# A change to a kernel

A Trainium2 kernel in Tile for eight cores. Each change is traced through the code before it is run; then its result is given, and at the end why.

## The inputs

From the reference program:

~~~python
D_MODEL = 2048
BATCH = 1
SEQ = 2048
DEPTH = 1
D_MIX = D_MODEL
W_POOL = D_MIX // 2
W_LRU = D_MIX - W_POOL
POOL_WINDOWS = (2, 4, 8, 16)
N_POOL_GROUPS = len(POOL_WINDOWS)
POOL_GROUP = W_POOL // N_POOL_GROUPS
N_LRU_HEADS = 4
LRU_HEAD = W_LRU // N_LRU_HEADS
N_DIR = 2
CONV_WIDTH = 4
LRU_C = 8.0
EPS = 1e-6
kernel_name = "bidir_hybrid_pool_rglru_block"
_first_inputs = setup_float32
_narrow_inputs = setup_float32
~~~

The reference program's inputs, by name, type and shape, before any split over the cores:

~~~text
x: bfloat16 [1, 2048, 2048]
c: bfloat16 [1, 2048]
norm_g: bfloat16 [1, 2048]
w_ada: bfloat16 [1, 2048, 6144]
b_ada: bfloat16 [1, 6144]
w_in: bfloat16 [1, 2048, 4096]
b_in: bfloat16 [1, 4096]
w_pool: bfloat16 [1, 4, 256, 256]
b_pool: bfloat16 [1, 4, 256]
pool_scale: bfloat16 [1, 1024]
conv_w: bfloat16 [1, 4, 1024]
conv_b: bfloat16 [1, 1024]
w_gate: bfloat16 [1, 2, 4, 256, 512]
b_gate: bfloat16 [1, 2, 4, 512]
lru_lambda: bfloat16 [1, 2, 1024]
out_norm_pool_g: bfloat16 [1, 1024]
out_norm_lru_g: bfloat16 [1, 1024]
w_out: bfloat16 [1, 2048, 2048]
b_out: bfloat16 [1, 2048]
final_norm_g: bfloat16 [2048]
~~~

## The kernel

This version passes the check below.

~~~python
import numpy as np
import ml_dtypes
from concourse import mybir, bass
from concourse.replica_groups import get_dma_mask_from_physical, logical_to_physical_core_id
from concourse.libnrt import PhysicalAddress
Q = ("core_b", "hbm")
AF = mybir.ActivationFunctionType
ALU = mybir.AluOpType
AX = mybir.AxisListType
BF = mybir.dt.bfloat16
F32 = mybir.dt.float32
NB = 416
LAG = 2
def input_shard_spec():
    return {
        "w_out": (None, None, Q),
        "b_out": (None, Q),
        "final_norm_g": (Q,),
        "conv_w": (None, None, Q),
        "conv_b": (None, Q),
        "w_pool": (None, Q, None, None),
        "b_pool": (None, Q, None),
        "pool_scale": (None, Q),
        "w_gate": (None, None, Q, None, None),
        "b_gate": (None, None, Q, None),
        "lru_lambda": (None, None, Q),
        "out_norm_pool_g": (None, Q),
        "out_norm_lru_g": (None, Q),
    }
def band_tables():
    S = 2048
    tab = np.zeros((8, 128, NB), np.float32)
    for pid in range(8):
        th, q = pid // 4, pid % 4
        w = (2, 4, 8, 16)[q]
        lo, hi = w // 2, w - w // 2 - 1
        def coef(s, t):
            a, b = max(t - lo, 0), min(t + hi, S - 1)
            v = 1.0 / (b - a + 1) if a <= s <= b else 0.0
            return v - (1.0 if s == t else 0.0)
        base = th * 1024
        for slot, j in ((0, 0), (1, 3), (2, 7)):
            for d in range(128):
                t = base + j * 128 + d
                for s in range(max(0, d - 16), min(128, d + 17)):
                    tab[pid, s, slot * 128 + d] = coef(base + j * 128 + s, t)
        for d in range(8):
            t = base + 3 * 128 + d
            for s in range(112, 128):
                tab[pid, s, 384 + d] = coef(base + 2 * 128 + s, t)
            t = base + 3 * 128 + 120 + d
            for s in range(16):
                tab[pid, s, 392 + d] = coef(base + 4 * 128 + s, t)
        if th == 1:
            for d in range(8):
                for s in range(8):
                    tab[pid, s, 400 + d] = coef(base - 8 + s, base + d)
        else:
            for d in range(8):
                for s in range(8):
                    tab[pid, 8 + s, 408 + d] = coef(base + 1024 + s, base + 1016 + d)
    return tab.astype(ml_dtypes.bfloat16)
def mask_tables():
    m = np.zeros((8, 128, 34), np.float32)
    for pid in range(8):
        th, q = pid // 4, pid % 4
        m[pid, :, 0] = 1.0 if th == 1 else 0.0
        m[pid, :, 1] = 1.0 if th == 0 else 0.0
        part = (1 - th) * 4 + q
        v = np.zeros((8, 4), np.float32)
        if th == 1:
            v[part, 0:2] = 1.0
        else:
            v[part, 2:4] = 1.0
        m[pid, :, 2:] = v.reshape(-1)[None, :]
    return m
def kernel(tc, ins, outs):
    nc = tc.nc
    V, A, P, T, S = nc.vector, nc.scalar, nc.gpsimd, nc.tensor, nc.sync
    G8 = [list(range(8))]
    out = outs[0]
    x, w_in, w_ada = ins["x"], ins["w_in"], ins["w_ada"]
    ident_d = nc.inline_tensor(np.eye(128, dtype=ml_dtypes.bfloat16), name="ident_d")
    band_d = nc.inline_tensor(band_tables(), name="band_d")
    mask_d = nc.inline_tensor(mask_tables(), name="mask_d")
    pS = S.partition_id()
    thS, qS = pS // 4, pS & 3
    pP = P.partition_id()
    qP = pP & 3
    pV = V.partition_id()
    thV = pV // 4
    with tc.sbuf_pool(name="main", bufs=1) as mp, tc.psum_pool(name="psum", bufs=8) as pp:
        used = [0]
        def at(name, shape, dt, off=None):
            n = int(np.prod(shape[1:])) * (4 if dt == F32 else 2)
            if off is None:
                off = used[0]
                used[0] = off + (n + 31) // 32 * 32
            return mp.tile(shape, dt, name=name, offset=off)
        def psum(shape=(128, 512), dt=F32):
            return pp.tile(list(shape), dt, name="ps", tag="ps")
        big = at("big", [128, 16448], F32)
        RECV = big[:].rearrange("p (j r f) -> p j r f", j=8, r=8)
        hT = big[:, 0:8192].bitcast(BF).rearrange("p (k t) -> p k t", k=16)
        w_ul = big[:, 8192:10240].bitcast(BF).rearrange("p (k t) -> p k t", k=16)
        w_up = big[:, 10240:12288].bitcast(BF).rearrange("p (k t) -> p k t", k=16)
        w_g = big[:, 12288:16384].bitcast(BF).rearrange("p (k t) -> p k t", k=16)
        a_all = big[:, 8192:12288].rearrange("p (k t) -> p k t", k=4)
        B0 = used[0]
        xt = [at("x%d" % j, [128, 2048], BF) for j in range(8)]
        trs = [at("tr%d" % j, [128, 1024], F32, off=B0 + j * 4096) for j in range(2)]
        tis = [at("ti%d" % j, [128, 1024], BF, off=B0 + 8192 + j * 2048) for j in range(2)]
        a2s = [at("a2%d" % j, [128, 1024], BF, off=B0 + 12288 + j * 2048) for j in range(2)]
        tns = [at("tn%d" % j, [128, 1024], BF, off=B0 + 16384 + j * 2048) for j in range(2)]
        used[0] = B0
        YP = [at("YP%d" % h, [128, 4, 516], F32) for h in range(2)]
        YL = [at("YL%d" % h, [128, 4, 516], F32) for h in range(2)]
        C0 = used[0]
        wada_s = at("wada_s", [128, 16, 512], BF)
        wada_g = at("wada_g", [128, 16, 512], BF, off=C0)
        bx = at("bx", [128, 4, 1024], BF, off=C0)
        vv = at("vv", [128, 4, 1024], BF, off=C0 + 8192)
        hh = at("hh", [128, 4, 1024], BF)
        D0 = used[0]
        w_o = at("w_o", [128, 16, 512], BF)
        xs = [at("xs%d" % j, [128, 2048], BF, off=D0 + j * 4096) for j in range(2)]
        sqj = at("sqj", [128, 2048], BF, off=D0 + 8192)
        xh = at("xh", [16, 2048], BF, off=D0 + 12288)
        wgate = at("wgate", [128, 2, 2, 512], BF)
        wpool = at("wpool", [128, 2, 256], BF)
        ident = at("ident", [128, 128], BF)
        ones = at("ones", [128, 128], BF)
        band = at("band", [128, NB], BF)
        mask = at("mask", [128, 34], F32)
        Vc = at("Vc", [16, 128], BF)
        V1 = at("V1", [68, 128], BF)
        cT = at("cT", [128, 16], F32)
        V2 = at("V2", [36, 128], BF)
        v1T = at("v1T", [128, 68], F32)
        v2T = at("v2T", [128, 36], F32)
        th_c = at("th_c", [128, 16], F32)
        cact = at("cact", [128, 16], BF)
        modl = at("modl", [128, 4], F32)
        MOD = at("MOD", [128, 8, 4], F32)
        gs = at("gs", [128, 16], F32)
        shc = at("shc", [128, 16], BF)
        car = at("car", [128, 2], F32)
        CAR = at("CAR", [128, 8, 2], F32)
        epst = at("epst", [128, 1], F32)
        hv = at("hv", [128, 36], F32)
        bU = at("bU", [128, 2], F32)
        bG = at("bG", [128, 4], F32)
        hG = at("hG", [128, 4], F32)
        kk = at("kk", [128, 24], F32)
        ssx = [at("ssx%d" % j, [128, 1], F32) for j in range(9)]
        rx = [at("rx%d" % j, [128, 1], F32) for j in range(9)]
        mh = at("mh", [128, 16], F32)
        rr = [at("rr%d" % j, [128, 4], F32) for j in range(4)]
        rq = [at("rq%d" % j, [128, 4], F32) for j in range(4)]
        gcol = at("gcol", [128, 4], F32)
        ghi = at("ghi", [128, 4], BF)
        glo = at("glo", [128, 4], F32)
        gate_bc = at("gate_bc", [128, 512], F32)
        gb_bc = at("gb_bc", [128, 512], F32)
        fg_bc = at("fg_bc", [128, 512], BF)
        bo_bc = at("bo_bc", [128, 512], BF)
        hTh = at("hTh", [128, 16, 16], BF)
        U0 = used[0]
        ulru = at("ulru", [128, 2, 1032], BF)
        uc = at("uc", [128, 2, 1024], BF)
        upool = at("upool", [128, 8, 256], BF)
        y2p = at("y2p", [128, 2, 1024], BF, off=used[0] - 4096)
        uhalo = at("uhalo", [16, 256], BF)
        uht = at("uht", [128, 2, 16], BF)
        pooled = at("pooled", [128, 2, 1024], BF)
        yl = at("yl", [128, 2, 1024], BF, off=used[0] - 4096)
        yp = at("yp", [128, 2, 1024], BF)
        y2l = at("y2l", [128, 2, 1024], BF, off=used[0] - 4096)
        payP = [at("payP%d" % h, [128, 516], F32) for h in range(2)]
        payL = [at("payL%d" % h, [128, 516], F32) for h in range(2)]
        zts = [at("zt%d" % h, [128, 512], BF) for h in range(3)]
        yzs = [at("yz%d" % h, [128, 512], BF) for h in range(3)]
        caccs = [at("cacc%d" % h, [128, 512], F32) for h in range(2)]
        dg = at("dg", [128, 8, 128], BF)
        O0 = U0
        t1s = [at("t1_%d" % i, [128, 512], F32, off=O0 + i * 2048) for i in range(2)]
        xbs = [at("xb_%d" % i, [128, 512], F32, off=O0 + 4096 + i * 2048) for i in range(2)]
        xos = [at("xo_%d" % i, [128, 512], BF, off=O0 + 8192 + i * 1024) for i in range(2)]
        pays = [at("po_%d" % i, [128, 257], F32, off=O0 + 8192 + 2048 + i * 1056) for i in range(2)]
        sjunk = at("sjunk", [128, 512], BF, off=O0 + 8192 + 2048 + 2112)
        fss = at("fss", [128, 32], F32)
        E = mybir.EngineType
        order = tc.manual_schedule(engines={E.PE, E.DVE, E.Activation, E.Pool, E.SP})
        order.__enter__()
        rows = lambda ap: ap.rearrange("(k p) -> k p", p=128)
        def ld_win(dst, c0, off, halves=2):
            for h in range(halves):
                k = 16 // halves
                S.dma_start(
                    out=dst[:, h * k:(h + 1) * k, c0:c0 + 256],
                    in_=w_in[0, h * k * 128:(h + 1) * k * 128, bass.ds(qS * 256 + off, 256)].rearrange("(k p) n -> p k n", p=128),
                )
        def ld_x(j):
            S.dma_start(out=xt[j][:], in_=x[0, bass.ds(thS * 1024 + j * 128, 128), :])
        A.dma_start(out=Vc[:], in_=rows(ins["c"][0]))
        A.dma_start(out=ident[:], in_=ident_d[:, :])
        A.dma_start(out=V1[0:16, :], in_=rows(ins["norm_g"][0]))
        A.dma_start(out=V1[16:64, :], in_=rows(ins["b_ada"][0]))
        A.dma_start(out=V1[64:68, :], in_=ins["lru_lambda"][0].rearrange("n (k p) -> (n k) p", p=128))
        ld_x(0)
        ld_x(1)
        for s in range(2):
            S.dma_start(
                out=wada_s[:, :, s * 256:(s + 1) * 256],
                in_=w_ada[0, :, bass.ds(pS * 256 + s * 2048, 256)].rearrange("(k p) n -> p k n", p=128),
            )
        P.dma_start(out=mask[:], in_=mask_d[bass.ds(pP, 1)].rearrange("o p n -> p (o n)"))
        P.dma_start(out=V2[20:28, :], in_=ins["b_gate"][0, :, 0].rearrange("n (k p) -> (n k) p", p=128))
        P.dma_start(out=V2[28:32, :], in_=rows(ins["b_ada"][0, bass.ds(qP * 512 + 4096, 512)]))
        P.dma_start(out=V2[6:8, :], in_=rows(ins["b_pool"][0, 0]))
        P.dma_start(out=V2[8:10, :], in_=rows(ins["pool_scale"][0]))
        P.dma_start(out=V2[32:34, :], in_=rows(ins["out_norm_pool_g"][0]))
        P.dma_start(out=V2[34:36, :], in_=rows(ins["out_norm_lru_g"][0]))
        P.dma_start(out=band[:], in_=band_d[bass.ds(pP, 1)].rearrange("o p n -> p (o n)"))
        ld_win(w_ul, 0, 1024)
        S.dma_start(out=V2[12:20, :], in_=ins["conv_w"][0].rearrange("t (k p) -> (t k) p", p=128))
        S.dma_start(out=V2[10:12, :], in_=rows(ins["conv_b"][0]))
        for i in range(3):
            S.dma_start(out=V2[2 * i:2 * i + 2, :], in_=rows(ins["b_in"][0, bass.ds(qS * 256 + 1024 * (i + 1), 256)]))
        ld_x(2)
        V.memset(mh[:], -0.5)
        V.memset(epst[:], 1e-6)
        V.memset(big[:, 16384:16448], 0.0)
        V.memset(ones[:], 1.0)
        def stat(j, src, rows, vec=False):
            if vec:
                V.scalar_tensor_tensor(out=sqj[0:rows, :], in0=src, scalar=1.0, in1=src, op0=ALU.mult, op1=ALU.mult, accum_out=ssx[j][0:rows, :])
            else:
                A.activation(sqj[0:rows, :], src, AF.Square, accum_out=ssx[j][0:rows, :])
        def stat2(j, rows):
            V.tensor_scalar(ssx[j][0:rows, :], ssx[j][0:rows, :], 1.0 / 2048, 1e-6, op0=ALU.mult, op1=ALU.add)
            P.tensor_tensor(rx[j][0:rows, :], ssx[j][0:rows, :], mh[0:rows, 0:1], op=ALU.pow)
        def pre(j):
            V.tensor_scalar(xs[j % 2][:], xt[j][:], rx[j][:], None, op0=ALU.mult)
        def x_T(ch, K4):
            pt = psum((128, 4, 256), BF)
            for jj in range(2):
                for k in range(4):
                    K = K4 * 4 + k
                    T.transpose(pt[:, k, jj * 128:(jj + 1) * 128], xs[jj][:, K * 128:(K + 1) * 128], ident[:])
            o = hT[:, K4 * 4:K4 * 4 + 4, ch * 256:(ch + 1) * 256]
            if K4 % 2 == 1:
                A.activation(o, pt[:], AF.Copy)
            else:
                V.tensor_copy(o, pt[:])
        def x_chunk(ch):
            for K4 in range(4):
                x_T(ch, K4)
        def u_lru_cols(src, c0, n):
            pu = psum()
            for m in range(2):
                for K in range(16):
                    T.matmul(pu[:, m * n:(m + 1) * n], lhsT=w_ul[:, K, m * 128:(m + 1) * 128], rhs=src[:, K, c0:c0 + n], start=(K == 0), stop=(K == 15))
            return pu
        def u_pool(j, ev=True):
            pu = psum()
            for jj in range(2):
                for K in range(16):
                    T.matmul(pu[:, jj * 256:(jj + 1) * 256], lhsT=hT[:, K, (j + jj) * 128:(j + jj + 1) * 128], rhs=w_up[:, K, :], start=(K == 0), stop=(K == 15))
            if ev:
                A.activation(upool[:, j:j + 2, :].rearrange("p j c -> p (j c)"), pu[:], AF.Copy)
            return pu
        def conv(a, b):
            for m in range(2):
                ct = caccs[m][:, 0:b - a]
                V.tensor_scalar(ct, ulru[:, m, a:b], hv[:, 12 + m:13 + m], hv[:, 10 + m:11 + m], op0=ALU.mult, op1=ALU.add)
                for k in range(1, 4):
                    V.scalar_tensor_tensor(out=(uc[:, m, a:b] if k == 3 else ct), in0=ulru[:, m, a + k:b + k], scalar=hv[:, 12 + k * 2 + m:13 + k * 2 + m], in1=ct, op0=ALU.mult, op1=ALU.add)
        ps = psum()
        T.matmul(ps[:, 0:16], lhsT=Vc[:], rhs=ident[0:16, 0:16], start=True, stop=True)
        V.tensor_copy(cT[:], ps[:, 0:16])
        A.activation(th_c[:], cT[:], AF.Tanh, scale=0.5)
        V.tensor_scalar(th_c[:], th_c[:], 0.5, 0.5, op0=ALU.mult, op1=ALU.add)
        V.tensor_tensor(cact[:], th_c[:], cT[:], op=ALU.mult)
        stat(0, xt[0][:], 128)
        stat(1, xt[1][:], 128, vec=True)
        stat2(0, 128)
        pre(0)
        stat2(1, 128)
        pre(1)
        x_chunk(0)
        ps = psum()
        T.matmul(ps[:, 0:68], lhsT=V1[:], rhs=ident[0:68, 0:68], start=True, stop=True)
        V.tensor_copy(v1T[:], ps[:, 0:68])
        lam = v1T[:, 64:68]
        V.tensor_scalar(kk[:, 0:4], lam, -1.0, None, op0=ALU.mult)
        V.tensor_tensor(kk[:, 4:8], lam, kk[:, 0:4], op=ALU.max)
        A.activation(kk[:, 8:12], kk[:, 4:8], AF.Exp, scale=-1.0)
        A.activation(kk[:, 8:12], kk[:, 8:12], AF.Ln, bias=1.0)
        V.tensor_scalar(kk[:, 0:4], kk[:, 0:4], 0.0, None, op0=ALU.max)
        V.tensor_tensor(kk[:, 8:12], kk[:, 8:12], kk[:, 0:4], op=ALU.add)
        V.tensor_scalar(kk[:, 12:16], kk[:, 8:12], -4.0, None, op0=ALU.mult)
        V.tensor_scalar(kk[:, 20:24], kk[:, 8:12], 4.0, None, op0=ALU.mult)
        psm = psum()
        for j in range(4):
            for K in range(16):
                T.matmul(psm[:, j:j + 1], lhsT=wada_s[:, K, j * 128:(j + 1) * 128], rhs=cact[:, K:K + 1], start=(K == 0), stop=(K == 15))
        V.tensor_copy(modl[:], psm[:, 0:4])
        V.tensor_copy(xt[3][:, 0:4], modl[:])
        with tc.collective(replica_groups=G8, shared_outs=[MOD[:]], sems=1) as cc:
            n = cc.remote_dma_broadcast_einops(MOD[:], modl[:], remote_sem=cc.sems[0], repeat="R p f -> S p R f")
            cc.wait_inc(cc.sems[0], n, acquire=[MOD[:]])
        ld_x(3)
        ld_win(w_up, 0, 0)
        S.dma_start(out=xh[0:8, :], in_=x[0, bass.ds(thS * 1016, 8), :])
        S.dma_start(out=xh[8:16, :], in_=x[0, bass.ds(thS * 1016 + 1024, 8), :])
        ld_x(4)
        ld_x(5)
        ld_x(6)
        ld_x(7)
        for h in range(2):
            S.dma_start(
                out=wada_g[:, h * 8:(h + 1) * 8, :],
                in_=w_ada[0, h * 1024:(h + 1) * 1024, bass.ds(qS * 512 + 4096, 512)].rearrange("(k p) n -> p k n", p=128),
            )
        S.dma_start(out=wgate[:, 0], in_=ins["w_gate"][0, 0, 0].rearrange("(k p) e -> p k e", p=128))
        S.dma_start(out=wgate[:, 1], in_=ins["w_gate"][0, 1, 0].rearrange("(k p) e -> p k e", p=128))
        S.dma_start(out=wpool[:], in_=ins["w_pool"][0, 0].rearrange("(k p) e -> p k e", p=128))
        ld_win(w_g, 0, 2048)
        ld_win(w_g, 256, 3072)
        S.dma_start(out=fg_bc[:], in_=ins["final_norm_g"][:].partition_broadcast(128))
        S.dma_start(out=bo_bc[:], in_=ins["b_out"][0].partition_broadcast(128))
        ps = psum()
        T.matmul(ps[:, 0:36], lhsT=V2[:], rhs=ident[0:36, 0:36], start=True, stop=True)
        r2 = lambda ap: ap.rearrange("p (r i) -> p r i", i=2)
        V.tensor_tensor(r2(gs[:]), MOD[:, :, 2:4], r2(v1T[:, 32:48]), op=ALU.add)
        V.tensor_tensor(r2(shc[:]), MOD[:, :, 0:2], r2(v1T[:, 16:32]), op=ALU.add)
        V.scalar_tensor_tensor(out=gs[:], in0=gs[:], scalar=1.0, in1=v1T[:, 0:16], op0=ALU.add, op1=ALU.mult)
        psb = psum()
        for m in range(2):
            for K in range(16):
                T.matmul(psb[:, m:m + 1], lhsT=w_ul[:, K, m * 128:(m + 1) * 128], rhs=shc[:, K:K + 1], start=(K == 0), stop=(K == 15))
        for K in range(10):
            V.tensor_scalar(w_ul[:, K, :], w_ul[:, K, :], gs[:, K:K + 1], None, op0=ALU.mult)
        for K in range(10, 16):
            A.activation(w_ul[:, K, :], w_ul[:, K, :], AF.Copy, scale=gs[:, K:K + 1])
        stat(2, xt[2][:], 128)
        stat(3, xt[3][:], 128)
        V.tensor_copy(v2T[:], ps[:, 0:36])
        V.tensor_scalar(hv[:], v2T[:], 0.5, None, op0=ALU.mult)
        V.tensor_tensor(bU[:], psb[:, 0:2], v2T[:, 0:2], op=ALU.add)
        def u_ev(pu, ch):
            for m in range(2):
                o = ulru[:, m, 2 + ch * 256: 2 + (ch + 1) * 256]
                if m == 0:
                    V.tensor_scalar(o, pu[:, 0:256], bU[:, 0:1], None, op0=ALU.add)
                else:
                    A.activation(o, pu[:, 256:512], AF.Identity, bias=bU[:, 1:2])
        pu0 = u_lru_cols(hT, 0, 256)
        stat2(2, 128)
        pre(2)
        stat2(3, 128)
        pre(3)
        for K4 in range(2, 4):
            o = w_up[:, K4 * 4:K4 * 4 + 4, :]
            P.tensor_tensor(o, o, gs[:, K4 * 4:K4 * 4 + 4].unsqueeze(2).to_broadcast([128, 4, 256]), op=ALU.mult)
        x_chunk(1)
        u_ev(pu0, 0)
        stat(8, xh[:], 16)
        stat(4, xt[4][:], 128)
        pu = u_lru_cols(hT, 256, 256)
        stat2(8, 16)
        V.tensor_scalar(xh[:], xh[:], rx[8][0:16, :], None, op0=ALU.mult)
        for K in range(8):
            V.tensor_scalar(w_up[:, K, :], w_up[:, K, :], gs[:, K:K + 1], None, op0=ALU.mult)
        ph = psum((128, 16, 16), BF)
        for K in range(16):
            T.transpose(ph[:, K, :], xh[:, K * 128:(K + 1) * 128], ident[0:16, 0:16])
        V.tensor_copy(hTh[:], ph[:])
        stat2(4, 128)
        pre(4)
        u_ev(pu, 1)
        stat(5, xt[5][:], 128)
        u_pool(0)
        puh = u_lru_cols(hTh, 0, 16)
        for m in range(2):
            V.tensor_scalar(ulru[:, m, 0:2], puh[:, m * 16 + 6:m * 16 + 8], bU[:, m:m + 1], mask[:, 0:1], op0=ALU.add, op1=ALU.mult)
            V.tensor_scalar(ulru[:, m, 1026:1027], puh[:, m * 16 + 8:m * 16 + 9], bU[:, m:m + 1], mask[:, 1:2], op0=ALU.add, op1=ALU.mult)
        stat2(5, 128)
        pre(5)
        stat(6, xt[6][:], 128)
        x_chunk(2)
        conv(0, 256)
        stat2(6, 128)
        pre(6)
        stat(7, xt[7][:], 128)
        pu = u_lru_cols(hT, 512, 256)
        stat2(7, 128)
        pre(7)
        u_ev(pu, 2)
        u_pool(2)
        conv(256, 511)
        puh = psum()
        for m in range(2):
            for K in range(16):
                T.matmul(puh[:, m * 16:(m + 1) * 16], lhsT=w_up[:, K, m * 128:(m + 1) * 128], rhs=hTh[:, K, :], start=(K == 0), stop=(K == 15))
        x_chunk(3)
        A.activation(uht[:], puh[:, 0:32].rearrange("p (m t) -> p m t", m=2), AF.Copy)
        conv(511, 767)
        pu = u_lru_cols(hT, 768, 256)
        u_ev(pu, 3)
        conv(767, 1024)
        psm = psum()
        for j in range(4):
            for K in range(16):
                T.matmul(psm[:, j:j + 1], lhsT=wada_g[:, K, j * 128:(j + 1) * 128], rhs=cact[:, K:K + 1], start=(K == 0), stop=(K == 15))
        u_pool(4)
        psg = psum()
        for m in range(4):
            for K in range(16):
                T.matmul(psg[:, m:m + 1], lhsT=w_g[:, K, m * 128:(m + 1) * 128], rhs=shc[:, K:K + 1], start=(K == 0), stop=(K == 15))
        puh = psum((16, 2, 128), BF)
        for m in range(2):
            T.transpose(puh[:, m, :], uht[:, m, :], ident[:])
        def gate_mm(d, e):
            res = []
            for hf in range(2):
                pg = psum()
                for K in range(2):
                    T.matmul(pg[:], lhsT=wgate[:, d, K, e * 128:(e + 1) * 128], rhs=uc[:, K, hf * 512:(hf + 1) * 512], start=(K == 0), stop=(K == 1))
                res.append(pg)
            return res
        def rev(ap, d):
            return ap[:, ::-1] if d else ap
        def lru_gates(i):
            d, m = i // 2, i % 2
            tr, ti = trs[i % 2], tis[i % 2]
            for dst, e, b in ((tr, m, 0), (ti, 2 + m, 2)):
                pr = gate_mm(d, e)
                for hf in range(2):
                    o = rev(dst[:], d)[:, hf * 512:(hf + 1) * 512]
                    A.activation(o, pr[hf][:], AF.Tanh, bias=hv[:, 20 + d * 4 + b + m:21 + d * 4 + b + m])
        def lru_act(i):
            tr, tn = trs[i % 2], tns[i % 2]
            A.activation(a_all[:, i, :], tr[:], AF.Exp, bias=kk[:, 12 + i:13 + i], scale=kk[:, 12 + i:13 + i])
            A.activation(tn[:], tr[:], AF.Tanh, bias=kk[:, 20 + i:21 + i], scale=kk[:, 20 + i:21 + i])
        def lru_vec(i):
            d, m = i // 2, i % 2
            ti, a2, tn = tis[i % 2], a2s[i % 2], tns[i % 2]
            V.tensor_scalar(ti[:], ti[:], 1.0, None, op0=ALU.add)
            P.tensor_tensor(vv[:, i, :], ti[:], rev(uc[:, m, :], d), op=ALU.mult)
            V.tensor_tensor(a2[:], a_all[:, i, :], a_all[:, i, :], op=ALU.mult)
            V.scalar_tensor_tensor(out=bx[:, i, :], in0=a2[:], scalar=1.0, in1=tn[:], op0=ALU.add, op1=ALU.mult)
        def lru_bx(i):
            A.activation(bx[:, i, :], bx[:, i, :], AF.Sqrt)
            V.tensor_tensor(bx[:, i, :], bx[:, i, :], vv[:, i, :], op=ALU.mult)
        def scan(c, init):
            f = lambda t: t[:, bass.ds(c, 1), :].rearrange("p o t -> p (o t)")
            V.tensor_tensor_scan(f(hh), f(a_all), f(bx), initial=init, op0=ALU.mult, op1=ALU.add)
        for h in range(2):
            S.dma_start(
                out=w_o[:, h * 8:(h + 1) * 8, :],
                in_=ins["w_out"][0, h * 1024:(h + 1) * 1024, :].rearrange("(k p) n -> p k n", p=128),
            )
        wo_ops = [lambda K=K: P.tensor_tensor(w_o[:, K, :], w_o[:, K, :], gate_bc[:], op=ALU.mult) for K in range(16)]
        def wo(n):
            for _ in range(min(n, len(wo_ops))):
                wo_ops.pop(0)()
        def band_mix(m, hf):
            pb = psum()
            for jj in range(4):
                j = hf * 4 + jj
                c = jj * 128
                slot = 0 if j == 0 else (2 if j == 7 else 1)
                ms = slice(m * 128, (m + 1) * 128)
                T.matmul(pb[:, c:c + 128], lhsT=upool[:, j, ms], rhs=band[:, slot * 128:(slot + 1) * 128], start=True, stop=False)
                if j > 0:
                    T.matmul(pb[:, c:c + 8], lhsT=upool[:, j - 1, ms], rhs=band[:, 384:392], start=False, stop=False)
                else:
                    T.matmul(pb[:, c:c + 8], lhsT=uhalo[:, ms], rhs=band[0:16, 400:408], start=False, stop=False)
                if j < 7:
                    T.matmul(pb[:, c + 120:c + 128], lhsT=upool[:, j + 1, ms], rhs=band[:, 392:400], start=False, stop=True)
                else:
                    T.matmul(pb[:, c + 120:c + 128], lhsT=uhalo[:, ms], rhs=band[0:16, 408:416], start=False, stop=True)
            V.tensor_copy(pooled[:, m, hf * 512:(hf + 1) * 512], pb[:])
        def pool_mm(m, hf):
            pq = psum()
            for K in range(2):
                T.matmul(pq[:], lhsT=wpool[:, K, m * 128:(m + 1) * 128], rhs=pooled[:, K, hf * 512:(hf + 1) * 512], start=(K == 0), stop=(K == 1))
            V.tensor_scalar(yp[:, m, hf * 512:(hf + 1) * 512], pq[:], v2T[:, 6 + m:7 + m], v2T[:, 8 + m:9 + m], op0=ALU.add, op1=ALU.mult)
        lru_gates(0)
        lru_act(0)
        V.tensor_copy(uhalo[:], puh[:].rearrange("p m c -> p (m c)"))
        V.tensor_tensor(gcol[:], psm[:, 0:4], v2T[:, 28:32], op=ALU.add)
        V.tensor_copy(ghi[:], gcol[:])
        V.tensor_tensor(glo[:], gcol[:], ghi[:], op=ALU.subtract)
        for i in range(4):
            V.tensor_scalar(dg[:, i, :], ident[:], gcol[:, i:i + 1], None, op0=ALU.mult)
            V.tensor_scalar(dg[:, 4 + i, :], ident[:], glo[:, i:i + 1], None, op0=ALU.mult)
        V.tensor_tensor(bG[:], psg[:, 0:4], v2T[:, 2:6], op=ALU.add)
        V.tensor_scalar(hG[:], bG[:], 0.5, None, op0=ALU.mult)
        lru_vec(0)
        pgt = psum()
        for i in range(4):
            T.matmul(pgt[:, i * 128:(i + 1) * 128], lhsT=ones[:], rhs=dg[:, i, :], start=True, stop=False)
            T.matmul(pgt[:, i * 128:(i + 1) * 128], lhsT=ones[:], rhs=dg[:, 4 + i, :], start=False, stop=True)
        pu6 = u_pool(6, ev=False)
        V.tensor_copy(gate_bc[:], pgt[:])
        lru_gates(1)
        lru_act(1)
        V.tensor_copy(upool[:, 6:8, :].rearrange("p j c -> p (j c)"), pu6[:])
        lru_vec(1)
        P.tensor_tensor(gb_bc[:], gate_bc[:], bo_bc[:], op=ALU.mult)
        wo(1)
        for m in range(2):
            for hf in range(2):
                band_mix(m, hf)
        lru_gates(2)
        lru_act(2)
        lru_vec(2)
        wo(2)
        for K in range(16):
            V.tensor_scalar(w_g[:, K, :], w_g[:, K, :], gs[:, K:K + 1], None, op0=ALU.mult)
        lru_gates(3)
        lru_act(3)
        lru_vec(3)
        for m in range(2):
            for hf in range(2):
                pool_mm(m, hf)
        wo(8)
        zi = [0]
        def g_mm(c0, hf):
            res = []
            for m in range(2):
                pg = psum()
                for K in range(16):
                    T.matmul(pg[:], lhsT=w_g[:, K, c0 + m * 128:c0 + (m + 1) * 128], rhs=hT[:, K, hf * 512:(hf + 1) * 512], start=(K == 0), stop=(K == 15))
                res.append(pg)
            return res
        def g_ev(res, g0, y, pay, hf):
            for m in range(2):
                pg = res[m]
                zt, yz = zts[zi[0] % 3], yzs[zi[0] % 3]
                zi[0] += 1
                A.activation(zt[:], pg[:], AF.Tanh, bias=hG[:, g0 + m:g0 + m + 1], scale=0.5)
                V.scalar_tensor_tensor(out=yz[:], in0=pg[:], scalar=bG[:, g0 + m:g0 + m + 1], in1=y[:, m, hf * 512:(hf + 1) * 512], op0=ALU.add, op1=ALU.mult)
                gn = hv[:, 32 + g0 + m:33 + g0 + m]
                V.tensor_scalar(zt[:], zt[:], gn, gn, op0=ALU.mult, op1=ALU.add)
                V.tensor_tensor(pay[:, m * 256:(m + 1) * 256].bitcast(BF), zt[:], yz[:], op=ALU.mult)
        def sumsq(y2, pays):
            pss = psum()
            for j in range(8):
                for m in range(2):
                    T.matmul(pss[:, j:j + 1], lhsT=y2[:, m, j * 128:(j + 1) * 128], rhs=ones[:, 0:1], start=(m == 0), stop=(m == 1))
            for hf in range(2):
                V.tensor_copy(pays[hf][:, 512:516], pss[:, hf * 4:hf * 4 + 4])
        def arms(fn):
            for arm in tc.SwitchCoreId([mybir.EngineType.Pool], n=128):
                fn(arm)
        def target(arm, rank):
            base = arm.logical - arm.logical % 8
            dst = logical_to_physical_core_id(base + rank, arm.node_id_4, trn_type="TRN2")
            pa = PhysicalAddress.from_phys(dst, node_id=arm.node_id_4)
            return pa, get_dma_mask_from_physical(arm.pa.phys, dst), dst
        def count(arm, senders):
            base = arm.logical - arm.logical % 8
            tot = 0
            for s in senders:
                p = logical_to_physical_core_id(base + s, arm.node_id_4, trn_type="TRN2")
                tot += bin(get_dma_mask_from_physical(p, arm.pa.phys)).count("1")
            return tot
        with tc.collective(replica_groups=G8, shared_outs=[CAR[:]] + [t[:] for t in YP + YL], sems=5) as cc:
            sC = cc.sems[0]
            def gather(Y, pay, sem):
                def fn(arm):
                    r = arm.logical % 8
                    g0 = r - r % 4
                    for t in range(4):
                        pa, mk, _ = target(arm, g0 + t)
                        cc.remote_dma(Y[:, r % 4, :], pay[:], remote_sem=sem, pid=pa.pnc, routing_id=pa.rid, dma_engine_mask=mk)
                    cc.wait_inc(sem, count(arm, range(g0, g0 + 4)), acquire=[Y[:]])
                arms(fn)
            gp0 = g_mm(0, 0)
            for i in range(4):
                lru_bx(i)
            for m in range(2):
                scan(thV * 2 + m, 0.0)
                V.tensor_copy(car[:, m:m + 1], hh[:, bass.ds(thV * 2 + m, 1), 1023:1024].rearrange("p o t -> p (o t)"))
            n = cc.remote_dma_broadcast_einops(CAR[:], car[:], remote_sem=sC, repeat="R p f -> S p R f")
            cc.wait_inc(sC, n, acquire=[CAR[:]])
            g_ev(gp0, 0, yp, payP[0], 0)
            for m in range(2):
                A.activation(y2p[:, m, :], yp[:, m, :], AF.Square)
            gp1 = g_mm(0, 1)
            sumsq(y2p, payP)
            gather(YP[0], payP[0], cc.sems[1])
            for m in range(2):
                c = 2 - thV * 2 + m
                part = (pV + 4) & 7
                V.tensor_copy(car[:, m:m + 1], CAR[:, bass.ds(part, 1), m:m + 1].rearrange("p o t -> p (o t)"))
                scan(c, car[:, m:m + 1])
                V.tensor_tensor(yl[:, m, :], hh[:, m, :], hh[:, 2 + m, ::-1], op=ALU.add)
            g_ev(gp1, 0, yp, payP[1], 1)
            gather(YP[1], payP[1], cc.sems[2])
            for m in range(2):
                A.activation(y2l[:, m, :], yl[:, m, :], AF.Square)
            wo(32)
            gl0 = g_mm(256, 0)
            sumsq(y2l, payL)
            g_ev(gl0, 2, yl, payL[0], 0)
            gather(YL[0], payL[0], cc.sems[3])
            P.memset(big[:, 8192:12288], 0.0)
            gl1 = g_mm(256, 1)
            g_ev(gl1, 2, yl, payL[1], 1)
            gather(YL[1], payL[1], cc.sems[4])
        def rnorm(Y, i):
            V.tensor_reduce(rr[i][:], Y[:, :, 512:516].rearrange("p s j -> p j s"), axis=AX.X, op=ALU.add)
            V.tensor_scalar(rr[i][:], rr[i][:], 1.0 / 1024, 1e-6, op0=ALU.mult, op1=ALU.add)
            P.tensor_tensor(rq[i][:], rr[i][:], mh[:, 0:4], op=ALU.pow)
        def oproj(Y, j, k0):
            po = psum()
            jj = j % 4
            for K in range(8):
                T.matmul(po[:], lhsT=Y[j // 4][:, K // 2, (K % 2) * 256 + jj * 64:(K % 2) * 256 + (jj + 1) * 64].bitcast(BF), rhs=w_o[:, k0 + K, :], start=(K == 0), stop=(K == 7))
            return po
        fts = lambda j: (fss[:, j * 2:j * 2 + 2], fss[:, 16 + j * 2:18 + j * 2])
        def final_a(j):
            ft, fr = fts(j)
            V.tensor_reduce(ft, RECV[:, j, :, 256:257].rearrange("p (t s) o -> p t (s o)", s=4), axis=AX.X, op=ALU.add, apply_absolute_value=True)
            A.activation(fr, ft, AF.Sqrt, scale=1.0 / 2048, bias=epst[:])
        def final_b(j):
            ft, fr = fts(j)
            V.reciprocal(fr, fr)
            for t in range(2):
                o = RECV[:, j, t * 4:(t + 1) * 4, 0:256].bitcast(BF)
                if t == 0 or j >= 6:
                    V.tensor_scalar(o, o, fr[:, t:t + 1], None, op0=ALU.mult)
                else:
                    A.activation(o, o, AF.Copy, scale=fr[:, t:t + 1])
                S.dma_start(out=out[0, t * 1024 + j * 128:t * 1024 + (j + 1) * 128, :].rearrange("p (s n) -> p s n", s=4), in_=o)
        def ld_xo(j):
            b = j % 2
            S.dma_start(out=xos[b][:], in_=x[0, bass.ds(thS * 1024 + j * 128, 128), bass.ds(qS * 512, 512)])
            P.tensor_tensor(xbs[b][:], xos[b][:], gb_bc[:], op=ALU.add)
        with tc.collective(replica_groups=G8, shared_outs=[big[:]], sems=8) as cc:
            for h in range(2):
                rnorm(YP[h], h)
            ld_xo(0)
            rnorm(YL[0], 2)
            ld_xo(1)
            for j in range(8):
                b = j % 2
                if j == 2:
                    rnorm(YL[1], 3)
                if j >= LAG:
                    final_a(j - LAG)
                pP = oproj(YP, j, 0)
                V.scalar_tensor_tensor(out=t1s[b][:], in0=pP[:], scalar=rq[j // 4][:, j % 4:j % 4 + 1], in1=xbs[b][:], op0=ALU.mult, op1=ALU.add)
                pL = oproj(YL, j, 8)
                V.scalar_tensor_tensor(out=t1s[b][:], in0=pL[:], scalar=rq[2 + j // 4][:, j % 4:j % 4 + 1], in1=t1s[b][:], op0=ALU.mult, op1=ALU.add)
                A.activation(sjunk[:], t1s[b][:], AF.Square, accum_out=pays[b][:, 256:257])
                (V if j >= 6 else P).tensor_tensor(pays[b][:, 0:256].bitcast(BF), t1s[b][:], fg_bc[:], op=ALU.mult)
                def fn(arm, j=j, b=b):
                    r = arm.logical % 8
                    pa, mk, _ = target(arm, 0)
                    cc.remote_dma(RECV[:, j, r, :], pays[b][:], remote_sem=cc.sems[j], pid=pa.pnc, routing_id=pa.rid, dma_engine_mask=mk)
                    if r == 0:
                        cc.wait_inc(cc.sems[j], count(arm, range(8)), acquire=[RECV[:, j]])
                arms(fn)
                if j + 2 < 8:
                    ld_xo(j + 2)
                if j >= LAG:
                    final_b(j - LAG)
            for j in range(8 - LAG, 8):
                final_a(j)
                final_b(j)
        order.__exit__(None, None, None)
~~~

## The check

Each version is built for the chip and then run in the instruction-level simulator with its race detector on. The run must end, and the outputs must be finite and agree with the reference within bounds. A version can fail by a data race, a semaphore race, a deadlock, NaN or inf, wrong values, a read of memory that it has not written, or a refusal by the build. The simulator fills memory that was never written with NaN and refuses most reads of bytes that still belong to an earlier tile. Tile gives a tile its slot at its first write; tiles of one tag take their slots in the order in which the code first writes them, while other ready work may be reordered; a deadlock over slots is found when the kernel is built.

## Change 1, to the kernel above

~~~diff
--- before.py
+++ after.py
@@ -182,12 +182,11 @@
         yzs = [at("yz%d" % h, [128, 512], BF) for h in range(3)]
         caccs = [at("cacc%d" % h, [128, 512], F32) for h in range(2)]
         dg = at("dg", [128, 8, 128], BF)
-        O0 = U0
-        t1s = [at("t1_%d" % i, [128, 512], F32, off=O0 + i * 2048) for i in range(2)]
-        xbs = [at("xb_%d" % i, [128, 512], F32, off=O0 + 4096 + i * 2048) for i in range(2)]
-        xos = [at("xo_%d" % i, [128, 512], BF, off=O0 + 8192 + i * 1024) for i in range(2)]
-        pays = [at("po_%d" % i, [128, 257], F32, off=O0 + 8192 + 2048 + i * 1056) for i in range(2)]
-        sjunk = at("sjunk", [128, 512], BF, off=O0 + 8192 + 2048 + 2112)
+        t1s = [at("t1_%d" % i, [128, 512], F32, off=C0 + i * 2048) for i in range(2)]
+        xbs = [at("xb_%d" % i, [128, 512], F32, off=C0 + 4096 + i * 2048) for i in range(2)]
+        xo = at("xo", [128, 8, 512], BF, off=C0 + 8192)
+        pays = [at("po_%d" % i, [128, 257], F32, off=U0 + i * 1056) for i in range(2)]
+        sjunk = at("sjunk", [128, 512], BF, off=U0 + 2112)
         fss = at("fss", [128, 32], F32)
         E = mybir.EngineType
         order = tc.manual_schedule(engines={E.PE, E.DVE, E.Activation, E.Pool, E.SP})
@@ -288,36 +287,30 @@
         pre(0)
         stat2(1, 128)
         pre(1)
-        x_chunk(0)
         ps = psum()
         T.matmul(ps[:, 0:68], lhsT=V1[:], rhs=ident[0:68, 0:68], start=True, stop=True)
         V.tensor_copy(v1T[:], ps[:, 0:68])
-        lam = v1T[:, 64:68]
-        V.tensor_scalar(kk[:, 0:4], lam, -1.0, None, op0=ALU.mult)
-        V.tensor_tensor(kk[:, 4:8], lam, kk[:, 0:4], op=ALU.max)
-        A.activation(kk[:, 8:12], kk[:, 4:8], AF.Exp, scale=-1.0)
-        A.activation(kk[:, 8:12], kk[:, 8:12], AF.Ln, bias=1.0)
-        V.tensor_scalar(kk[:, 0:4], kk[:, 0:4], 0.0, None, op0=ALU.max)
-        V.tensor_tensor(kk[:, 8:12], kk[:, 8:12], kk[:, 0:4], op=ALU.add)
-        V.tensor_scalar(kk[:, 12:16], kk[:, 8:12], -4.0, None, op0=ALU.mult)
-        V.tensor_scalar(kk[:, 20:24], kk[:, 8:12], 4.0, None, op0=ALU.mult)
+        x_T(0, 0)
+        x_T(0, 1)
         psm = psum()
         for j in range(4):
             for K in range(16):
                 T.matmul(psm[:, j:j + 1], lhsT=wada_s[:, K, j * 128:(j + 1) * 128], rhs=cact[:, K:K + 1], start=(K == 0), stop=(K == 15))
         V.tensor_copy(modl[:], psm[:, 0:4])
         V.tensor_copy(xt[3][:, 0:4], modl[:])
+        x_T(0, 2)
+        x_T(0, 3)
         with tc.collective(replica_groups=G8, shared_outs=[MOD[:]], sems=1) as cc:
             n = cc.remote_dma_broadcast_einops(MOD[:], modl[:], remote_sem=cc.sems[0], repeat="R p f -> S p R f")
             cc.wait_inc(cc.sems[0], n, acquire=[MOD[:]])
         ld_x(3)
-        ld_win(w_up, 0, 0)
         S.dma_start(out=xh[0:8, :], in_=x[0, bass.ds(thS * 1016, 8), :])
         S.dma_start(out=xh[8:16, :], in_=x[0, bass.ds(thS * 1016 + 1024, 8), :])
         ld_x(4)
         ld_x(5)
         ld_x(6)
         ld_x(7)
+        ld_win(w_up, 0, 0)
         for h in range(2):
             S.dma_start(
                 out=wada_g[:, h * 8:(h + 1) * 8, :],
@@ -340,11 +333,11 @@
         for m in range(2):
             for K in range(16):
                 T.matmul(psb[:, m:m + 1], lhsT=w_ul[:, K, m * 128:(m + 1) * 128], rhs=shc[:, K:K + 1], start=(K == 0), stop=(K == 15))
-        for K in range(10):
+        stat(2, xt[2][:], 128)
+        for K in range(12):
             V.tensor_scalar(w_ul[:, K, :], w_ul[:, K, :], gs[:, K:K + 1], None, op0=ALU.mult)
-        for K in range(10, 16):
+        for K in range(12, 16):
             A.activation(w_ul[:, K, :], w_ul[:, K, :], AF.Copy, scale=gs[:, K:K + 1])
-        stat(2, xt[2][:], 128)
         stat(3, xt[3][:], 128)
         V.tensor_copy(v2T[:], ps[:, 0:36])
         V.tensor_scalar(hv[:], v2T[:], 0.5, None, op0=ALU.mult)
@@ -361,67 +354,59 @@
         pre(2)
         stat2(3, 128)
         pre(3)
-        for K4 in range(2, 4):
-            o = w_up[:, K4 * 4:K4 * 4 + 4, :]
-            P.tensor_tensor(o, o, gs[:, K4 * 4:K4 * 4 + 4].unsqueeze(2).to_broadcast([128, 4, 256]), op=ALU.mult)
         x_chunk(1)
         u_ev(pu0, 0)
         stat(8, xh[:], 16)
         stat(4, xt[4][:], 128)
+        stat2(4, 128)
+        pre(4)
+        stat(5, xt[5][:], 128)
         pu = u_lru_cols(hT, 256, 256)
+        stat2(5, 128)
+        pre(5)
         stat2(8, 16)
         V.tensor_scalar(xh[:], xh[:], rx[8][0:16, :], None, op0=ALU.mult)
-        for K in range(8):
-            V.tensor_scalar(w_up[:, K, :], w_up[:, K, :], gs[:, K:K + 1], None, op0=ALU.mult)
+        x_chunk(2)
+        u_ev(pu, 1)
+        stat(6, xt[6][:], 128)
+        stat2(6, 128)
+        pre(6)
+        stat(7, xt[7][:], 128)
+        pu = u_lru_cols(hT, 512, 256)
         ph = psum((128, 16, 16), BF)
         for K in range(16):
             T.transpose(ph[:, K, :], xh[:, K * 128:(K + 1) * 128], ident[0:16, 0:16])
         V.tensor_copy(hTh[:], ph[:])
-        stat2(4, 128)
-        pre(4)
-        u_ev(pu, 1)
-        stat(5, xt[5][:], 128)
-        u_pool(0)
         puh = u_lru_cols(hTh, 0, 16)
+        stat2(7, 128)
+        pre(7)
+        x_chunk(3)
+        u_ev(pu, 2)
+        lam = v1T[:, 64:68]
+        V.tensor_scalar(kk[:, 0:4], lam, -1.0, None, op0=ALU.mult)
+        V.tensor_tensor(kk[:, 4:8], lam, kk[:, 0:4], op=ALU.max)
+        A.activation(kk[:, 8:12], kk[:, 4:8], AF.Exp, scale=-1.0)
+        A.activation(kk[:, 8:12], kk[:, 8:12], AF.Ln, bias=1.0)
+        V.tensor_scalar(kk[:, 0:4], kk[:, 0:4], 0.0, None, op0=ALU.max)
+        V.tensor_tensor(kk[:, 8:12], kk[:, 8:12], kk[:, 0:4], op=ALU.add)
+        V.tensor_scalar(kk[:, 12:16], kk[:, 8:12], -4.0, None, op0=ALU.mult)
+        V.tensor_scalar(kk[:, 20:24], kk[:, 8:12], 4.0, None, op0=ALU.mult)
         for m in range(2):
             V.tensor_scalar(ulru[:, m, 0:2], puh[:, m * 16 + 6:m * 16 + 8], bU[:, m:m + 1], mask[:, 0:1], op0=ALU.add, op1=ALU.mult)
             V.tensor_scalar(ulru[:, m, 1026:1027], puh[:, m * 16 + 8:m * 16 + 9], bU[:, m:m + 1], mask[:, 1:2], op0=ALU.add, op1=ALU.mult)
-        stat2(5, 128)
-        pre(5)
-        stat(6, xt[6][:], 128)
-        x_chunk(2)
-        conv(0, 256)
-        stat2(6, 128)
-        pre(6)
-        stat(7, xt[7][:], 128)
-        pu = u_lru_cols(hT, 512, 256)
-        stat2(7, 128)
-        pre(7)
-        u_ev(pu, 2)
-        u_pool(2)
-        conv(256, 511)
-        puh = psum()
-        for m in range(2):
-            for K in range(16):
-                T.matmul(puh[:, m * 16:(m + 1) * 16], lhsT=w_up[:, K, m * 128:(m + 1) * 128], rhs=hTh[:, K, :], start=(K == 0), stop=(K == 15))
-        x_chunk(3)
-        A.activation(uht[:], puh[:, 0:32].rearrange("p (m t) -> p m t", m=2), AF.Copy)
-        conv(511, 767)
+        for K4 in range(4):
+            o = w_up[:, K4 * 4:K4 * 4 + 4, :]
+            P.tensor_tensor(o, o, gs[:, K4 * 4:K4 * 4 + 4].unsqueeze(2).to_broadcast([128, 4, 256]), op=ALU.mult)
         pu = u_lru_cols(hT, 768, 256)
+        conv(0, 511)
         u_ev(pu, 3)
-        conv(767, 1024)
-        psm = psum()
-        for j in range(4):
-            for K in range(16):
-                T.matmul(psm[:, j:j + 1], lhsT=wada_g[:, K, j * 128:(j + 1) * 128], rhs=cact[:, K:K + 1], start=(K == 0), stop=(K == 15))
-        u_pool(4)
+        conv(511, 1023 - 256)
+        conv(1023 - 256, 1024)
+        u_pool(0)
         psg = psum()
         for m in range(4):
             for K in range(16):
                 T.matmul(psg[:, m:m + 1], lhsT=w_g[:, K, m * 128:(m + 1) * 128], rhs=shc[:, K:K + 1], start=(K == 0), stop=(K == 15))
-        puh = psum((16, 2, 128), BF)
-        for m in range(2):
-            T.transpose(puh[:, m, :], uht[:, m, :], ident[:])
         def gate_mm(d, e):
             res = []
             for hf in range(2):
@@ -488,46 +473,57 @@
             for K in range(2):
                 T.matmul(pq[:], lhsT=wpool[:, K, m * 128:(m + 1) * 128], rhs=pooled[:, K, hf * 512:(hf + 1) * 512], start=(K == 0), stop=(K == 1))
             V.tensor_scalar(yp[:, m, hf * 512:(hf + 1) * 512], pq[:], v2T[:, 6 + m:7 + m], v2T[:, 8 + m:9 + m], op0=ALU.add, op1=ALU.mult)
+        V.tensor_tensor(bG[:], psg[:, 0:4], v2T[:, 2:6], op=ALU.add)
+        V.tensor_scalar(hG[:], bG[:], 0.5, None, op0=ALU.mult)
+        u_pool(2)
         lru_gates(0)
         lru_act(0)
-        V.tensor_copy(uhalo[:], puh[:].rearrange("p m c -> p (m c)"))
+        psm = psum()
+        for j in range(4):
+            for K in range(16):
+                T.matmul(psm[:, j:j + 1], lhsT=wada_g[:, K, j * 128:(j + 1) * 128], rhs=cact[:, K:K + 1], start=(K == 0), stop=(K == 15))
         V.tensor_tensor(gcol[:], psm[:, 0:4], v2T[:, 28:32], op=ALU.add)
         V.tensor_copy(ghi[:], gcol[:])
         V.tensor_tensor(glo[:], gcol[:], ghi[:], op=ALU.subtract)
+        u_pool(4)
+        lru_gates(1)
+        lru_act(1)
+        lru_vec(0)
         for i in range(4):
             V.tensor_scalar(dg[:, i, :], ident[:], gcol[:, i:i + 1], None, op0=ALU.mult)
             V.tensor_scalar(dg[:, 4 + i, :], ident[:], glo[:, i:i + 1], None, op0=ALU.mult)
-        V.tensor_tensor(bG[:], psg[:, 0:4], v2T[:, 2:6], op=ALU.add)
-        V.tensor_scalar(hG[:], bG[:], 0.5, None, op0=ALU.mult)
-        lru_vec(0)
+        u_pool(6)
+        puh = psum()
+        for m in range(2):
+            for K in range(16):
+                T.matmul(puh[:, m * 16:(m + 1) * 16], lhsT=w_up[:, K, m * 128:(m + 1) * 128], rhs=hTh[:, K, :], start=(K == 0), stop=(K == 15))
+        A.activation(uht[:], puh[:, 0:32].rearrange("p (m t) -> p m t", m=2), AF.Copy)
+        lru_gates(2)
+        lru_act(2)
+        lru_vec(1)
+        puh = psum((16, 2, 128), BF)
+        for m in range(2):
+            T.transpose(puh[:, m, :], uht[:, m, :], ident[:])
+        V.tensor_copy(uhalo[:], puh[:].rearrange("p m c -> p (m c)"))
         pgt = psum()
         for i in range(4):
             T.matmul(pgt[:, i * 128:(i + 1) * 128], lhsT=ones[:], rhs=dg[:, i, :], start=True, stop=False)
             T.matmul(pgt[:, i * 128:(i + 1) * 128], lhsT=ones[:], rhs=dg[:, 4 + i, :], start=False, stop=True)
-        pu6 = u_pool(6, ev=False)
         V.tensor_copy(gate_bc[:], pgt[:])
-        lru_gates(1)
-        lru_act(1)
-        V.tensor_copy(upool[:, 6:8, :].rearrange("p j c -> p (j c)"), pu6[:])
-        lru_vec(1)
-        P.tensor_tensor(gb_bc[:], gate_bc[:], bo_bc[:], op=ALU.mult)
-        wo(1)
         for m in range(2):
             for hf in range(2):
                 band_mix(m, hf)
-        lru_gates(2)
-        lru_act(2)
+        lru_gates(3)
+        lru_act(3)
         lru_vec(2)
-        wo(2)
         for K in range(16):
             V.tensor_scalar(w_g[:, K, :], w_g[:, K, :], gs[:, K:K + 1], None, op0=ALU.mult)
-        lru_gates(3)
-        lru_act(3)
-        lru_vec(3)
         for m in range(2):
             for hf in range(2):
                 pool_mm(m, hf)
-        wo(8)
+        lru_vec(3)
+        P.tensor_tensor(gb_bc[:], gate_bc[:], bo_bc[:], op=ALU.mult)
+        wo(4)
         zi = [0]
         def g_mm(c0, hf):
             res = []
@@ -588,27 +584,32 @@
                 V.tensor_copy(car[:, m:m + 1], hh[:, bass.ds(thV * 2 + m, 1), 1023:1024].rearrange("p o t -> p (o t)"))
             n = cc.remote_dma_broadcast_einops(CAR[:], car[:], remote_sem=sC, repeat="R p f -> S p R f")
             cc.wait_inc(sC, n, acquire=[CAR[:]])
+            S.dma_start(
+                out=xo[:],
+                in_=x[0, bass.ds(thS * 1024, 1024), bass.ds(qS * 512, 512)].rearrange("(j p) n -> p j n", p=128),
+            )
             g_ev(gp0, 0, yp, payP[0], 0)
             for m in range(2):
                 A.activation(y2p[:, m, :], yp[:, m, :], AF.Square)
-            gp1 = g_mm(0, 1)
+            gl0 = g_mm(256, 0)
             sumsq(y2p, payP)
             gather(YP[0], payP[0], cc.sems[1])
+            wo(5)
             for m in range(2):
                 c = 2 - thV * 2 + m
                 part = (pV + 4) & 7
                 V.tensor_copy(car[:, m:m + 1], CAR[:, bass.ds(part, 1), m:m + 1].rearrange("p o t -> p (o t)"))
                 scan(c, car[:, m:m + 1])
                 V.tensor_tensor(yl[:, m, :], hh[:, m, :], hh[:, 2 + m, ::-1], op=ALU.add)
+            for m in range(2):
+                A.activation(y2l[:, m, :], yl[:, m, :], AF.Square)
+            gp1 = g_mm(0, 1)
+            g_ev(gl0, 2, yl, payL[0], 0)
+            sumsq(y2l, payL)
             g_ev(gp1, 0, yp, payP[1], 1)
+            gather(YL[0], payL[0], cc.sems[3])
             gather(YP[1], payP[1], cc.sems[2])
-            for m in range(2):
-                A.activation(y2l[:, m, :], yl[:, m, :], AF.Square)
-            wo(32)
-            gl0 = g_mm(256, 0)
-            sumsq(y2l, payL)
-            g_ev(gl0, 2, yl, payL[0], 0)
-            gather(YL[0], payL[0], cc.sems[3])
+            wo(16)
             P.memset(big[:, 8192:12288], 0.0)
             gl1 = g_mm(256, 1)
             g_ev(gl1, 2, yl, payL[1], 1)
@@ -638,24 +639,23 @@
                 else:
                     A.activation(o, o, AF.Copy, scale=fr[:, t:t + 1])
                 S.dma_start(out=out[0, t * 1024 + j * 128:t * 1024 + (j + 1) * 128, :].rearrange("p (s n) -> p s n", s=4), in_=o)
-        def ld_xo(j):
+        def mk_xb(j):
             b = j % 2
-            S.dma_start(out=xos[b][:], in_=x[0, bass.ds(thS * 1024 + j * 128, 128), bass.ds(qS * 512, 512)])
-            P.tensor_tensor(xbs[b][:], xos[b][:], gb_bc[:], op=ALU.add)
+            P.tensor_tensor(xbs[b][:], xo[:, j, :], gb_bc[:], op=ALU.add)
         with tc.collective(replica_groups=G8, shared_outs=[big[:]], sems=8) as cc:
             for h in range(2):
                 rnorm(YP[h], h)
-            ld_xo(0)
+            mk_xb(0)
             rnorm(YL[0], 2)
-            ld_xo(1)
+            mk_xb(1)
             for j in range(8):
                 b = j % 2
                 if j == 2:
                     rnorm(YL[1], 3)
+                pP = oproj(YP, j, 0)
+                V.scalar_tensor_tensor(out=t1s[b][:], in0=pP[:], scalar=rq[j // 4][:, j % 4:j % 4 + 1], in1=xbs[b][:], op0=ALU.mult, op1=ALU.add)
                 if j >= LAG:
                     final_a(j - LAG)
-                pP = oproj(YP, j, 0)
-                V.scalar_tensor_tensor(out=t1s[b][:], in0=pP[:], scalar=rq[j // 4][:, j % 4:j % 4 + 1], in1=xbs[b][:], op0=ALU.mult, op1=ALU.add)
                 pL = oproj(YL, j, 8)
                 V.scalar_tensor_tensor(out=t1s[b][:], in0=pL[:], scalar=rq[2 + j // 4][:, j % 4:j % 4 + 1], in1=t1s[b][:], op0=ALU.mult, op1=ALU.add)
                 A.activation(sjunk[:], t1s[b][:], AF.Square, accum_out=pays[b][:, 256:257])
@@ -668,7 +668,7 @@
                         cc.wait_inc(cc.sems[j], count(arm, range(8)), acquire=[RECV[:, j]])
                 arms(fn)
                 if j + 2 < 8:
-                    ld_xo(j + 2)
+                    mk_xb(j + 2)
                 if j >= LAG:
                     final_b(j - LAG)
             for j in range(8 - LAG, 8):
~~~

### Trace

**Step 1. Inventory, in diff order.**
- Output-stage tiles: `t1s`, `xbs` move to C0..C0+8192; the two `xos` become one `xo` at C0+8192 (8 KiB); `pays`, `sjunk` stay in the U0 area.
- Prologue: the `lam`/`kk` chain moves later; `x_chunk(0)` is split into `x_T` calls around the modulation matmul; `ld_win(w_up, 0, 0)` moves after `ld_x(7)`.
- `w_ul` scaling splits 12/4 instead of 10/6; `stat(2)` moves before it.
- Middle: `w_up` scaling goes wholly to Pool; chunks, `u_pool`, `conv`, `ph`, `puh` are reordered; conv ranges become (0,511), (511,767), (767,1024).
- Gates: `psm` on `wada_g`, `u_pool`, `lru_gates/act/vec`, `dg`, `pgt`, `band_mix` and `wo` are reordered.
- First big collective: `xo` load added; `gl0` computed early; the `y2l` squares move ahead of `g_ev(gp1, ...)`; the gather of `YL[0]` precedes that of `YP[1]`; `wo(5)`, `wo(16)`.
- Output loop: `mk_xb` replaces `ld_xo`; `final_a` moves after the first accumulate.

**Step 2. Do the C0 tiles meet live data?** `bx` is C0..C0+8192 and `vv` is C0+8192..C0+16384. `vv` is last read in `lru_bx(3)`, `V.tensor_tensor(bx[:, i, :], bx[:, i, :], vv[:, i, :], ...)`, written before the `xo` load. `bx` is last read by the second pair of `scan` calls, written before `mk_xb(0)` first writes `xbs` and before `t1s` is written. `xo` is 8·512·2 = 8192 bytes and stops exactly at `hh`. `pays` and `sjunk` take 2112+1024 = 3136 bytes inside `ulru` (4128 bytes), whose last reader is `conv(1023 - 256, 1024)`. No interleaving here.

**Step 3. Prologue.** `xs[0]` and `xs[1]` are read by `x_T(0,0)` to `x_T(0,3)`, all written before `pre(2)`. `v1T` is copied before `gs` uses it. `kk` is written before `lru_act(0)`. `w_ul` columns 0–11 go to VectorE and 12–15 to ScalarE, so all 16 are covered before `pu0`. Nothing is left unscaled.

**Step 4. Chunks and convolution.** `pre(4)`, `pre(5)` follow `x_chunk(1)`; `pre(6)`, `pre(7)` follow `x_chunk(2)`. The name `pu` is rebound only after its `u_ev`: `u_ev(pu, 1)` before the 512 columns, `u_ev(pu, 2)` before the 768 columns. `conv(0,511)` reads `ulru` to column 510+3 = 513; chunk 1 writes 258..513. `conv(511,767)` reads to 769, and chunk 2 ends at 769. The last reads to 1026, written by the halo line. `caccs` holds 512 and the widest slice is 511. `xh` is scaled before `ph`, and `w_o`, which aliases `xs` and `xh`, is loaded after `x_chunk(3)` and `ph`.

**Step 5. Does `a_all` overwrite `w_up` too early?** `a_all` entries 0 and 1 cover the `w_ul` bytes; entries 2 and 3 cover `w_up`. `lru_act(0)` and `lru_act(1)` touch only `w_ul`, finished at the 768-column matmuls. `u_pool(6)` and the `puh` matmuls, the last `w_up` readers, precede `lru_act(2)`. All are views of the one tile `big`.

`wada_g` shares bytes with `bx`/`vv`: its `psm` matmuls come before `lru_vec(0)`, the first writer. For the pair buffers, `lru_vec(0)` reads `tis[0]`, `tns[0]` before `lru_gates(2)` and `lru_act(2)` rewrite them; `lru_vec(1)` precedes `lru_gates(3)`. `uhalo` and `upool[:, 6:8]` are written before `band_mix`.

**Step 6. PSUM slots.** Numbering the `psum()` calls, among the long-lived ones are `puh` on `hTh` (22nd, read after the 26th is made), `psg` (29th, read before the 30th), and in the collective `gp0` (61, 62), `gl0` (63, 64), `gp1` (66, 67), `gl1` (69, 70). The live count never nears eight, and each eighth successor follows the last read of its predecessor.

**Step 7. `wo` count.** 4 + 5 + min(16, 7) = 16, all before `oproj`. `gate_bc` exists before `wo(4)`.

**Step 8. Do the moved `y2l` squares meet live `yp`?** The layout lines are `yp = at("yp", [128, 2, 1024], BF)` and then `y2l = at("y2l", [128, 2, 1024], BF, off=used[0] - 4096)`. `yp` is 2·1024·2 = 4096 bytes, so `y2l` is exactly the bytes of `yp`.

New order in the collective:
1. `A.activation(y2l[:, m, :], yl[:, m, :], AF.Square)`, m = 0, 1
2. `gp1 = g_mm(0, 1)`
3. `g_ev(gl0, 2, yl, payL[0], 0)`
4. `sumsq(y2l, payL)`
5. `g_ev(gp1, 0, yp, payP[1], 1)`

Item 5 reads `in1=y[:, m, hf * 512:(hf + 1) * 512]` with y = `yp`, hf = 1: columns 512..1023 of both m. So `yp` is still needed after `y2l` is first written. The earlier text had `g_ev(gp1, ...)` ahead of the squares; nothing in the diff moves `y2l` elsewhere or copies `yp`. The overlap is certain on every core.

**Step 9. Which failure does that become?** The two are separate tiles over the same bytes, and a tile's release depends on all its accessors. The first `y2l` write must therefore await the release of `yp`, which needs the two item 5 VectorE reads.

`tc.manual_schedule` lists all five engines, so the written order is taken per engine. On VectorE, item 5 comes after item 3's `V.tensor_scalar(zt[:], zt[:], gn, gn, ...)`, which needs item 3's `A.activation(zt[:], pg[:], AF.Tanh, ...)`. On ScalarE that tanh is queued behind the item 1 squares; the Trainium skill's PSUM page says the ScalarE and VectorE queues are strict FIFO.

The cycle is: square of `y2l` → release of `yp` → VectorE read in item 5 → VectorE scale in item 3 → ScalarE tanh in item 3 → square of `y2l`. `sumsq(y2l, payL)` adds another: its VectorE copies need the squares and stand before item 5. No slot or data frees it, and a slot cycle is found when the kernel is built.

Were the placement not to wait, item 5 would read bytes holding squares of `yl`, a stale-tile read or wrong values. How the builder treats explicit offsets is not printed, so that remains the alternative.

**Step 10. Remaining places.** `payL[0]` is complete before its gather: `sumsq` writes 512:516 and `g_ev` the rest. The gathers of `YL[0]` and `YP[1]` keep their own semaphores 3 and 2, and every core swaps them alike. `mk_xb(j + 2)` rewrites `xbs[b]` after its only reader for trip j. `final_a(j - LAG)` still follows the `arms(fn)` wait of trip j-2.

**Step 11. Weighing.** One fault stands: `y2l` is written over `yp` while `g_ev(gp1, 0, yp, ...)` still has to read it. It does not depend on timing. With release by last accessor and fixed engine order it closes into a cycle, so the forecast is a deadlock reported at build, with a stale-tile read or wrong values less likely.

Verdict before the run: it deadlocks (chance of passing: 4 in 100).

### Result

The version deadlocked.

~~~text
concourse.bass_interp.DeadlockException: Deadlock detected!
Tile y2l_207 (needed by I-2122, InstActivation from kernel.py::605) is waiting for a slot of tag 'offset=173152 bytes=4096 bufs=1 align_bytes=32' of pool 'main' (bufs=1); all of that tag's slots are held by yp_206.
If the tiles on a line above must be live at the same time, raise bufs= for their tag or give some of them another tag.
If tiles on the same bytes must be live at the same time, give one of them other bytes, for example with offset= or a larger ring window.
Core 0, ins I-2123, InstActivation from kernel.py::605 deadlocked waiting for instruction I-2122, InstActivation from kernel.py::605 to start in instruction I-2123
Core 0, ins I-2158, InstActivation from kernel.py::541 deadlocked waiting for instruction I-2123, InstActivation from kernel.py::605 to start in instruction I-2158
Core 0, ins I-2159, InstTensorScalarPtr from kernel.py::542 deadlocked waiting for instruction I-2158, InstActivation from kernel.py::541 to complete in instruction I-2159
Core 0, ins I-2160, InstTensorScalarPtr from kernel.py::544 deadlocked waiting for instruction I-2158, InstActivation from kernel.py::541 to complete in instruction I-2160
Core 0, ins I-2160, InstTensorScalarPtr from kernel.py::544 deadlocked waiting for instruction I-2159, InstTensorScalarPtr from kernel.py::542 to start in instruction I-2160
Core 0, ins I-2161, InstTensorTensor from kernel.py::545 deadlocked waiting for instruction I-2159, InstTensorScalarPtr from kernel.py::542 to complete in instruction I-2161
Core 0, ins I-2161, InstTensorTensor from kernel.py::545 deadlocked waiting for instruction I-2160, InstTensorScalarPtr from kernel.py::544 to complete in instruction I-2161
Core 0, ins I-2162, InstActivation from kernel.py::541 deadlocked waiting for instruction I-2158, InstActivation from kernel.py::541 to start in instruction I-2162
[cut]
~~~

## Trying a fix

Steps 8 and 9 found this: I-2122, a `y2l` square, awaits `yp_206`'s 4096 bytes at 173152; tanh I-2158 queues behind the squares. `y2l` needs other bytes. `uc` is finished with after `lru_vec(3)` and costs no space; moving the squares back would undo the change's order.

~~~diff
--- before.py
+++ after.py
@@ -176,5 +176,5 @@
         yl = at("yl", [128, 2, 1024], BF, off=used[0] - 4096)
         yp = at("yp", [128, 2, 1024], BF)
-        y2l = at("y2l", [128, 2, 1024], BF, off=used[0] - 4096)
+        y2l = at("y2l", [128, 2, 1024], BF, off=U0 + 4128)
         payP = [at("payP%d" % h, [128, 516], F32) for h in range(2)]
         payL = [at("payL%d" % h, [128, 516], F32) for h in range(2)]
~~~

`ulru` takes 2·1032·2 = 4128 bytes, so `y2l` covers exactly the 4096 bytes of `uc`. The last readers of `uc`, the gate matmuls and the Pool product in `lru_vec(3)`, precede the squares and need nothing from them. `pays` and `sjunk` end at U0+3136, and `y2p` starts at U0+8224. The total does not grow. The remaining risk is a fault elsewhere in the large reordering that the deadlock hid. Chance of passing: 84 in 100.

The patched version passed the check.

The run confirms that moving `y2l` to the bytes of `uc` removes the deadlock, and that no second fault stops the check; the patched version was not run on a chip. The patch cures the fault. The new order of the squares, `gp1` and both `g_ev` calls stays, and no bytes are added. The squares now await the readers of `uc`, all written before the collective. The printed code shows no further place to mend.

## Why change 1 failed

The deciding rule, settled for Tile and seen in the message, is that a tile placed by `off=` on occupied bytes waits at its first write for the last use of the tile written there earlier. Here that last use is `g_ev(gp1, 0, yp, payP[1], 1)`, which stands behind the squares through the fixed order of `tc.manual_schedule`. The starting kernel was protected because it wrote both `yp` evaluations before the `y2l` squares.

On a chip. The build stops while the instructions are being ordered, so no program exists and nothing reaches a chip.

The trace in hindsight. Step 8 found the overlap and the late read of `yp`, and step 9 turned it into a cycle. The printed part of the message shows the slot wait, the tanh behind the squares and the VectorE instructions behind the tanh; the read in item 5 that closes the cycle follows from the code. The recounts hold: `psum()` calls 61 to 70 in step 6, 4 + 5 + 7 = 16 in step 7, and 4096 bytes in step 8. Step 9 left open how explicit offsets are treated; the message settles it, since the tile waits for the slot instead of reading stale bytes. The further cycle through `sumsq(y2l, payL)` follows from the code, but the printed part of the message does not list it. The other places closed in steps 2 to 7 and 10 are consistent with the patched version's pass.

To carry over. When a reordering moves the first write of a tile placed by `off=`, or a use of the tile that holds those bytes before it, check that no use of the earlier tile depends on that first write, through data or through an engine's fixed order.
